# A change to a kernel

A Trainium2 kernel in raw Bass. Each change is traced through the code before it is run; then its result is given, and at the end why.

## The inputs

From the reference program:

~~~python
D_MODEL = 1024
BATCH = 1
SEQ = 2048
DEPTH = 1
DEC_BATCH = 8
DEC_SEQ = 4
PAST_LEN = 2048
PAGE_SIZE = 128
W_GROUP = D_MODEL // 4
D_MIX = 4 * W_GROUP
N_HEADS = 4
HEAD_DIM = W_GROUP // N_HEADS
N_IN_COLS = 9 * W_GROUP
CONV_A = 4
CONV_B = 3
RGLRU_C = 8.0
POOL_WINDOWS = (2, 4, 8, 16)
POOL_BUF = max(POOL_WINDOWS) - 1
POOL_GROUP = W_GROUP // len(POOL_WINDOWS)
D_FF = 4 * D_MODEL
Q_BLOCK = 128
SB_BIAS_INIT = -7.0
ALPHA = (2.0 * DEPTH) ** 0.25
BETA = (8.0 * DEPTH) ** -0.25
LN_EPS = 1e-5
kernel_name = "hybrid_parallel_heads_decode_step"
~~~

The reference program's inputs, by name, type and shape:

~~~text
x_prompt: float32 [1, 2048, 1024]
x_sample: float32 [8, 4, 1024]
cache_k: float32 [1, 160, 128, 4, 64]
cache_v: float32 [1, 160, 128, 4, 64]
state_rglru_h: float32 [1, 8, 256]
state_conv_a: float32 [1, 8, 3, 256]
state_conv_b: float32 [1, 8, 2, 256]
state_pool: float32 [1, 8, 15, 256]
page_table: int32 [8, 16]
ln_in_g: float32 [1024]
ln_in_b: float32 [1024]
w_in: float32 [1, 1024, 2304]
conv_a_w: float32 [1, 4, 256]
conv_a_b: float32 [1, 256]
lru_wa: float32 [1, 4, 64, 64]
lru_ba: float32 [1, 256]
lru_wx: float32 [1, 4, 64, 64]
lru_bx: float32 [1, 256]
lru_lambda: float32 [1, 256]
conv_b_w: float32 [1, 3, 256]
sb_bias: float32 [1, 4]
pool_w: float32 [1, 4, 64, 64]
pool_scale: float32 [1, 256]
w_out: float32 [1, 1024, 1024]
ln1_g: float32 [1, 1024]
ln1_b: float32 [1, 1024]
w_ff1: float32 [1, 1024, 4096]
w_ff2: float32 [1, 4096, 1024]
ln2_g: float32 [1, 1024]
ln2_b: float32 [1, 1024]
~~~

## The kernel

This version passes the check below. Parts that the changes do not touch are left out, as marked.

~~~python
from contextlib import ExitStack, contextmanager
import numpy as np
import concourse.bass as bass
from concourse import mybir
F32 = mybir.dt.float32
F32R = mybir.dt.float32r
I32 = mybir.dt.int32
ACT = mybir.ActivationFunctionType
ALU = mybir.AluOpType
P = 128
D = 1024
KT = D // P
SEQ = 2048
DECB, DECT = 8, 4
SMP = DECB * DECT
TOK = SEQ + SMP
BLK = 416
NB = TOK // BLK
ROW = 104
NR = BLK // ROW
NC_IN = 18
# ... lines 22 to 35 left out
HD = 64
NH = 4
PAGE = 128
NPG = 16
PAST = NPG * PAGE
# ... lines 41 to 44 left out
CHW = 512
# ... lines 46 to 48 left out
BUFA, BUFB, BUFP = 3, 2, 15
WINDOWS = (2, 4, 8, 16)
FAR = -1e30
XA, GA, XB, GB, GC, Q, K, V, XP = range(9)
# ... lines 53 to 60 left out
CONST_ALL = 16 * 18
# ... lines 62 to 101 left out
SETS = [(c, h, a) for c in range(CH) for h in range(NH) for a in range(c, -1, -1)]
N_SETS, N_UNITS = len(SETS), 4 * len(SETS)
FIRST = [SETS.index((c, h, c)) for c in range(CH) for h in range(NH)]
FINAL = [SETS.index((c, h, 0)) for c in range(CH) for h in range(NH)]
ALONE = 20
SLOTS = N_UNITS + 4
SHARE = (50, 50, SLOTS - ALONE - 100)
SLOT_AT = {}
for _b, _n in enumerate(SHARE):
    for _j in range(_n):
        SLOT_AT[base_of(_b) + 8 + _j] = ALONE + sum(SHARE[:_b]) + _j
ROWS2 = (1, 2, 4, 6)
# ... lines 114 to 130 stand in the diff
LASTW = SEQ - (NB - 1) * BLK
# ... lines 132 to 142 stand in the diff
    return v, i, CHW if a < c else (i + 1) * P, a == c
def build(nc, x_all, w_all, pvec, lnp, rows2, gates_a, gates_x, poolw, sbh, sbr, masks, ident_d, ck, cv, ptab,
          st_h, st_a, st_b, st_p, y_out, kv_out, so_out):
    ctx = ExitStack()
    with ctx:
        def sb(name, shape, dt=F32, stack=ctx):
            return stack.enter_context(nc.sbuf_tensor(name, shape, dt))
# ... lines 150 to 157 left out
        wh = sb("w_hi", [P, 2, KT * P], F32R)
        wl = sb("w_lo", [P, 2, KT * P], F32R)
# ... lines 160 to 172 left out
        lam = sb("lam", [P, 2, 8])
        so = sb("so", [P, 2, SO_N])
        above = sb("above_diagonal", [P, P], F32R)
# ... lines 176 to 277 stand in the diff
        s_xin, s_t1st = [sem("xin_in_a"), sem("xin_in_b")], [sem("x1_stored_a"), sem("x1_stored_b")]
        s_ve, s_std, s_nmr = sem("var_made"), sem("std_made"), sem("nmr_made")
        s_nat = sem("tile_normalised")
        s_bt = sem("back_transposed")
        s_xh, s_xl = sem("x_hi_made"), sem("x_lo_made")
        s_pst, s_ev1 = sem("proj_step_done"), sem("proj_evacuated")
        s_stg = [sem(f"stage_stored{n}") for n in range(STG)]
# ... lines 285 to 290 left out
        s_axc, s_agp, s_agev, s_aact, s_amade = sem("a_conv_made"), sem("a_gates_done"), sem("a_gates_evacuated"), sem("a_act_done"), sem("ya_made")
        s_bmade = sem("yb_made")
        s_dmean, s_dgp, s_dev = sem("d_mean_made"), sem("d_product_done"), sem("yd_made")
        s_mst = [sem("ya_stored"), sem("yb_stored"), sem("yd_stored")]
        s_lam = sem("lambda_step")
        s_sodone = sem("states_collected")
        s_bm = sem("bmask_made")
        s_pt = sem("page_table_in")
# ... lines 299 to 308 left out
        s_tri, s_sel = sem("triangle_made"), sem("triangle_rounded")
# ... lines 310 to 322 left out
        s_row, s_out, s_so = sem("row_scaled"), sem("y_stored"), sem("state_stored")
# ... lines 324 to 343 left out
            def up(self, ins):
                ins.then_inc(self.sem, 1)
                self.n += 1
            def sync(self):
                wait_apart(self.eng, self.sem, self.base + self.n)
# ... lines 349 to 361 left out
        def _(sp):
# ... lines 363 to 366 left out
            def load_raw(p):
                if p >= 2:
                    sp.wait_ge(s_wl, p - 1)
                sp.dma_start(raw[:, p % 2, :], w_all[AT[PORD[p]] if p < NC_IN else p]).then_inc(s_raw[p % 2], 16)
            def load_rows(b):
                if b >= 2:
                    sp.wait_ge(s_bt, (b - 1) * KT)
                for j in range(NR):
                    at = b * BLK + j * ROW
                    sp.dma_start(x_rows(b)[0:ROW, j, :], x_all[at:at + ROW]).then_inc(s_xin[b % 2], 16)
            def store_x1(b, k):
                sp.wait_ge(s_xfa, b * 4 + k // 2 + 1)
                sp.wait_ge(s_xfd, b * 4 + k // 2 + 1)
                sp.dma_start(x1_d[k:k + 2, :, b * BLK:(b + 1) * BLK].rearrange("k p t -> p k t"), xf[:, k % 4:k % 4 + 2, :]).then_inc(s_t1st[k // 2 % 2], 16)
            def store_stage(j):
                p, b = P_STEPS[j]
                g, c = PORD[p]
                dst = kv_out[2 * (g == V) + c] if g in (K, V) else proj_d[AT[g, c]]
                sp.wait_ge(s_ev1, j + 1)
                sp.dma_start(dst[:, b * BLK:(b + 1) * BLK], stage[:, j % STG, :]).then_inc(s_stg[j % STG], 16)
# ... lines 387 to 398 left out
            for b in range(NB):
# ... lines 400 to 410 left out
                if b == 0:
                    load_raw(4)
                    load_raw(5)
                if b:
                    store_stage(b * GRP - 1)
            sp.wait_ge(s_mzero, 1)
            for c in range(2):
                for n, src in enumerate((gates_a, gates_x, poolw)):
# ... lines 419 to 446 stand in the diff
                for half in range(2):
# ... lines 448 to 453 stand in the diff
                for half in range(2):
# ... lines 455 to 460 stand in the diff
            def attention(tau):
                if tau % 4 == 0 and tau // 4 < N_SETS:
                    load_v(tau // 4)
                if tau % 4 == 3 and (tau + 5) // 4 < N_SETS:
                    load_k((tau + 5) // 4)
                if tau % 4 == 2 and (tau + 6) // 4 in FIRST:
                    load_q(FIRST.index((tau + 6) // 4))
                if tau % 4 == 3 and (tau - 7) // 4 in FINAL:
                    w = FINAL.index((tau - 7) // 4)
                    c, h = divmod(w, NH)
                    sp.wait_ge(s_yc, w + 1)
                    sp.dma_start(y_d[4 + h // 2, HD * (h % 2):HD * (h % 2) + HD, c * CHW:(c + 1) * CHW], ych[:, :]).then_inc(s_yc_st, 16)
            def cols(b):
                return slice(b * BLK, (b + 1) * BLK)
            def load_x1(b):
                if b:
                    sp.wait_ge(s_fev, (b - 1) * FT + KT)
                sp.dma_start(xr[:, :, :], x1_d[:, :, cols(b)].rearrange("k p t -> p k t")).then_inc(s_x1in, 16)
            def load_y(b):
                if b:
                    sp.wait_ge(s_bt, NB * KT + b * KT)
                if b > 1:
                    sp.wait_ge(s_out, 16 * NR * (b - 1))
                if b == NB - 1:
                    sp.wait_ge(s_glo, SUNITS)
                for k in (0, 6):
                    w = 4 if k == 0 else 2
                    sp.dma_start(yin[:, k:k + w, :], y_d[k:k + w, :, cols(b)].rearrange("k p t -> p k t")).then_inc(s_yin, 16)
            def load_y_attention(b):
                sp.wait_ge(s_yc_st, 16 * NEED[b])
                if b == NB - 1:
                    sp.wait_ge(s_yst, 32)
                sp.dma_start(yin[:, 4:6, :], y_d[4:6, :, cols(b)].rearrange("k p t -> p k t")).then_inc(s_yin2, 16)
# ... lines 494 to 496 left out
            def sample_inputs():
                sp.wait_ge(s_yc_st, 16 * CH * NH)
                sp.wait_ge(s_pt, 16)
                for c in range(2):
                    for n, src in enumerate((proj_d[AT[Q, c]], kv_out[c], kv_out[2 + c])):
                        sp.dma_start(kqs[:, 2 * n + c, :], src[:, SEQ:TOK]).then_inc(s_kqs, 16)
            def sample_pages(u):
                if u == 0:
# ... lines 505 to 522 stand in the diff
                    if r == 9:
                        for u in range(0, RING, 2):
                            sample_pages(u)
# ... lines 526 to 543 left out
                if b == 3:
                    if r == 0:
                        sample_inputs()
                    if r == 51:
                        sp.wait_ge(s_yse, 4)
                        for c in range(2):
                            sp.dma_start(y_d[4 + c, :, SEQ:TOK], ycs[:, c, :]).then_inc(s_yst, 16)
            for half, made, n in ((0, s_row, (NB - 1) * NR), (1, s_row2, 0)):
                for j in range(NR):
                    at = (NB - 1) * BLK + j * ROW
                    sp.wait_ge(made, n + j + 1)
                    sp.dma_start(y_out[at:at + ROW, half * 512:half * 512 + 512], nat3[0:ROW, j, half * 512:half * 512 + 512]).then_inc(s_out, 16)
            sp.wait_ge(s_out, 16 * NR * (NB + 1))
        @block.tensor
        def _(pe):
            def turn_back(b, k):
                if k == 0:
                    pe.wait_ge(s_nat, NR * (b + 1))
                if k >= 4 or b:
                    pe.wait_ge(s_xfd if k % 2 else s_xfa, b * 4 + (k - 4) // 2 + 1)
                for j in range(NR):
# ... lines 565 to 571 stand in the diff
                    pe.wait_ge(s_ev1, j - 2)
                out = PS[:, j % 3, 0:BLK]
# ... lines 574 to 579 stand in the diff
                    ins = pe.matmul(out, w_l, x_hi(b)[:, k, :], start=False, stop=(k == KT - 1))
                ins.then_inc(s_pst, 1)
            pe.wait_ge(s_const, 32)
            for k in range(KT):
                turn_back(0, k)
            for b in range(NB):
                for p in range(GRP):
# ... lines 587 to 590 left out
            def a_gates(n):
                pe.wait_ge(s_axc, n + 1)
                for what in (0, 1):
                    if n:
                        pe.wait_ge(s_agev, 2 * n - 1 + what)
                    pe.matmul(PS[:, 6 + what, 0:BLK], gsel[:, n // NB, what, :], axc[:, n % 2, :], start=True, stop=True).then_inc(s_agp, 1)
            def d_product(n):
                pe.wait_ge(s_dmean, n + 1)
# ... lines 599 to 615 stand in the diff
                    pe.wait_ge(s_klo, v + 1)
                    if v in FIRST:
                        pe.wait_ge(s_qlo, FIRST.index(v) + 1)
# ... lines 619 to 621 left out
                q = qs[:, (c * NH + h) % 2, i * P:(i + 1) * P]
# ... lines 623 to 653 left out
            def attention(tau):
                if tau < N_UNITS:
                    scores(tau)
                if 2 <= tau < N_UNITS + 2:
                    turn(tau - 2)
                if tau % 4 == 3 and tau // 4 < N_SETS:
                    turn_v(tau // 4)
                if tau % 4 == 2 and 0 <= (tau - 6) // 4 < N_SETS:
                    weigh((tau - 6) // 4)
# ... lines 663 to 824 left out
            def norm2_row(b, j):
                if j == 0:
                    pe.wait_ge(s_fev, (b + 1) * FT)
# ... lines 828 to 835 stand in the diff
                    attention_paused(ALONE)
                    pe.wait_ge(s_oev, 4)
                    first_half(xr)
                if n == KT:
                    pe.wait_ge(s_oev, KT)
                    second_half(xr, 0)
# ... lines 842 to 865 left out
            second_half(acc, NR)
        @block.scalar
        def _(act):
            own = Tally(act, s_act)
            def split_hi(p):
# ... lines 871 to 876 stand in the diff
            def block_std(b):
                act.wait_ge(s_ve, b + 1)
                act.activation(std[0:ROW, :], var[0:ROW, :], ACT.Sqrt).then_inc(s_std, 1)
# ... lines 880 to 883 left out
            def block_back(b, ks):
                for k in ks:
                    if k % 2 == 0:
                        q = b * 4 + k // 2
                        act.wait_ge(s_bt, b * KT + k + 1)
                        if q >= 2:
                            act.wait_ge(s_t1st[q % 2], 16 * (q // 2))
                            act.wait_ge(s_xl, b * KT + k - 3)
                        act.activation(xf[:, k % 4, :], PS[:, 4 + k % 4, 0:BLK], ACT.Identity, bias=ln_gb[:, 1, k:k + 1],
                                       scale=ln_gb[:, 0, k:k + 1]).then_inc(s_xfa, 1)
# ... lines 894 to 896 left out
                    act.activation(x_hi(b)[:, k, :], xf[:, k % 4, :], ACT.Copy).then_inc(s_xh, 1)
            def put_out(j):
                act.wait_ge(s_pst, j + 1)
                if j >= STG:
                    act.wait_ge(s_stg[j % STG], 16 * (j // STG))
                act.activation(stage[:, j % STG, :], PS[:, j % 3, 0:BLK], ACT.Copy).then_inc(s_ev1, 1)
            act.wait_ge(s_const, 32)
# ... lines 904 to 926 left out
            def a_act(n):
# ... lines 928 to 931 left out
                act.activation(ar[:, :], PS[:, 6, 0:BLK], ACT.Sigmoid, bias=pv[:, c, PBA:PBA + 1]).then_inc(s_agev, 1)
                act.wait_ge(s_agp, 2 * n + 2)
                act.activation(ai[:, :], PS[:, 7, 0:BLK], ACT.Sigmoid, bias=pv[:, c, PBX:PBX + 1]).then_inc(s_agev, 1)
                wait_apart(act, s_agev, 2 * n + 1)
                act.activation(at[:, :], ar[:, :], ACT.Exp, scale=lam[:, c, 2:3])
                own.op(act.activation(ar[:, :], ar[:, :], ACT.Tanh, scale=lam[:, c, 7:8]))
                act.activation(aq[:, :], ar[:, :], ACT.Sqrt)
                act.wait_ge(s_ain[n % 2], A_IN[n])
                act.activation(ag[:, n % 2, :], ag[:, n % 2, :], ACT.Gelu_apprx_tanh).then_inc(s_aact, 1)
            def d_act(n):
                act.wait_ge(s_dgp, n + 1)
# ... lines 943 to 966 stand in the diff
                    act.wait_ge(s_z, 4 * FIRST[w - 1])
                act.activation(qs[:, w % 2, :], qst[:, :], ACT.Copy).then_inc(s_qhi, 1)
            def round_k(v):
                act.wait_ge(s_kin2, 32 * (v + 1))
                if v >= 2:
                    act.wait_ge(s_z, 4 * (v - 1))
                act.activation(khl[:, v % 2, 0, :], kst[:, :], ACT.Copy).then_inc(s_khi, 1)
            def round_v(v):
# ... lines 975 to 977 left out
                act.activation(vhl[:, :, 0:HD], PS[:, 4, 0:4 * HD].rearrange("p (j d) -> p j d", d=HD), ACT.Copy).then_inc(s_vhi, 1)
            def sigmoids(t):
# ... lines 980 to 988 left out
                act.activation(nP[:, t % 6, 0:w], PS[:, 6, 0:w], ACT.Sigmoid, scale=-HD ** -0.5, bias=nbias_h[:, h:h + 1]).then_inc(s_sn, 1)
# ... lines 990 to 997 left out
            def low_part(w):
# ... lines 999 to 1001 left out
                act.activation(ytm[:, :], PS[HD:P, 3, :], ACT.Copy).then_inc(s_ylow, 1)
            def attention(tau):
                if 2 <= tau < N_UNITS + 2:
                    round_w(tau - 2)
                if tau < N_UNITS:
                    sigmoids(tau)
                if tau % 4 == 1 and (tau + 3) // 4 in FIRST:
                    round_q(FIRST.index((tau + 3) // 4))
                if tau % 4 == 2 and (tau + 2) // 4 < N_SETS:
                    round_k((tau + 2) // 4)
                if tau % 4 == 3 and tau // 4 < N_SETS:
                    round_v(tau // 4)
                if tau % 4 == 2 and (tau - 6) // 4 in FINAL:
                    low_part(FINAL.index((tau - 6) // 4))
# ... lines 1016 to 1033 left out
            def split_y(b, g):
                k = KORD[2 * g]
                act.wait_ge(s_yin2 if k == 4 else s_yin, 16 * (b + 1) if k == 4 else 32 * (b + 1))
                if b:
                    if g < 3:
                        act.wait_ge(s_afree, (b - 1) * 3 + g + 1)
                    else:
                        act.wait_ge(s_step, base_of(b - 1) + 56)
                act.activation(ah[:, k:k + 2, :], yin[:, k:k + 2, :], ACT.Copy).then_inc(s_yh, 1)
# ... lines 1043 to 1069 left out
            def norm1_back(b, ks):
                for k in ks:
                    if k % 2 == 0:
                        act.wait_ge(s_bt, (NB + b) * KT + k + 1)
                        act.activation(xr[:, k, :], PS[:, 4 + k % 4, 0:BLK], ACT.Identity, bias=ln_gb[:, 3, k:k + 1],
                                       scale=ln_gb[:, 2, k:k + 1]).then_inc(s_xfa, 1)
# ... lines 1076 to 1081 left out
            def z_low(e):
# ... lines 1083 to 1088 left out
                half = e % 2
                w = SMP if e < 2 else CHW
                at_ = half * SMP if e < 2 else 0
                act.activation(zlow[HD * half:HD * half + HD, 0:w], PS[HD - HD * half:P - HD * half, 3, at_:at_ + w], ACT.Copy).then_inc(s_zlow, 1)
            def sample_sigmoids(c):
# ... lines 1094 to 1097 left out
                act.activation(nS[:, cols], zS[:, 0:w], ACT.Sigmoid, bias=nbias_h[:, NH:NH + 1], scale=-HD ** -0.5).then_inc(s_sns, 1)
            def pages_hi(u):
# ... lines 1100 to 1107 left out
                act.activation(ghl[:, u % 2, 0, :], src, ACT.Copy).then_inc(s_ghi, 1)
# ... lines 1109 to 1115 left out
            def sample_rows(b):
# ... lines 1117 to 1119 left out
                act.activation(yrow[:, b % 2, :], PS[0:32, 3 + 3 * (b % 2), 0:2 * P], ACT.Copy).then_inc(s_yrow, 1)
            def sample(r):
                if r == K_AT - 1:
                    act.wait_ge(s_vnt, 1)
                    act.activation(vnw[:, 0, :], PS[0:SMP, 4, 0:2 * P], ACT.Copy).then_inc(s_vnh, 1)
# ... lines 1125 to 1136 left out
                    sample_w_hi(r - (K_AT + 19))
                for m in range(2 * (r - V_AT), 2 * (r - V_AT) + 2):
                    if 0 <= m < 32:
# ... lines 1140 to 1151 stand in the diff
                    split_y(b + 1, 3)
                if n and step_at(n - 1)[0] == "up":
                    hidden(n - 1)
# ... lines 1155 to 1183 left out
        def _(dve):
            own = Tally(dve, s_dve)
            def split_lo(p):
                dve.wait_ge(s_wh, p + 1)
                dve.tensor_tensor(wp_lo(p), raw[:, p % 2, :], wp_hi(p).bitcast(F32), ALU.subtract).then_inc(s_wl, 1)
# ... lines 1189 to 1296 left out
            def a_conv(n):
                c, b = divmod(n, NB)
                x = ax[:, n % 2, :]
                dve.wait_ge(s_ain[n % 2], A_IN[n])
                if b == 0:
                    op(dve.memset(x[:, 0:BUFA], 0.0))
                if n >= 2:
                    dve.wait_ge(s_agp, 2 * n - 2)
                conv(axc[:, n % 2, :], x, b, c, PCW, 4, BUFA, pv[:, c, PCB:PCB + 1])
                if b == NB - 1:
                    collect(c, SO_A, x, BUFA)
                dve.sem_inc(s_axc, 1)
            def a_rest(n):
# ... lines 1310 to 1329 left out
            def b_mix(n):
# ... lines 1331 to 1343 left out
                if n:
                    dve.wait_ge(s_mst[1], 16 * n)
                conv(bo, bu, b, c, PBW, 3, BUFB, 0.0)
                dve.tensor_tensor(bo[:, :], bo[:, :], bg[:, :], ALU.mult).then_inc(s_bmade, 1)
            def d_mix(n):
# ... lines 1349 to 1374 left out
                for rows, t in ((low, d1), (high, d2)):
                    own.up(dve.scalar_tensor_tensor(out=d5[rows, 0:n0], in0=t[rows, BUFP:BUFP + n0], scalar=pv[rows, c, PINV:PINV + 1],
                                                    in1=x[rows, BUFP:BUFP + n0], op0=ALU.mult, op1=ALU.subtract))
                    if b == NB - 1:
                        own.up(dve.scalar_tensor_tensor(out=d5[rows, n0:BLK].rearrange("p (b t) -> p b t", b=DECB),
                                                        in0=ext_at(t, BUFP)[rows][:, :, BUFP:], scalar=pv[rows, c, PINV:PINV + 1],
                                                        in1=ext_at(x, BUFP)[rows][:, :, BUFP:], op0=ALU.mult, op1=ALU.subtract))
                own.sync()
                if b == 0:
                    for rows, t in ((low, d1), (high, d2)):
                        own.up(dve.tensor_tensor(d5[rows, 0:16], t[rows, BUFP:BUFP + 16], mask[rows, DECT + 16 * c:DECT + 16 * c + 16],
                                                 ALU.mult))
# ... lines 1387 to 1406 stand in the diff
            def round_k(v):
                dve.wait_ge(s_khi, v + 1)
                dve.tensor_tensor(khl[:, v % 2, 1, :], kst[:, :], khl[:, v % 2, 0, :].bitcast(F32), ALU.subtract).then_inc(s_klo, 1)
            def round_v(v):
                dve.wait_ge(s_vhi, v + 1)
                dve.tensor_tensor(vhl[:, :, HD:P], PS[:, 4, 0:4 * HD].rearrange("p (j d) -> p j d", d=HD), vhl[:, :, 0:HD].bitcast(F32),
                                  ALU.subtract).then_inc(s_vlo, 1)
            def scan(t):
                v, i, w, top = unit(t)
                dve.wait_ge(s_sn, t + 1)
                dve.wait_ge(s_car, t + 1)
                n_t = nP[:, t % 6, :]
                dve.tensor_tensor_scan(rev(n_t[:, 0:w]), rev(n_t[:, 0:w]), rev(n_t[:, 0:w]), n_t[:, w:w + 1], ALU.mult,
                                       ALU.bypass).then_inc(s_scan2, 1)
            def mult(t):
                v, i, w, top = unit(t)
                dve.wait_ge(s_scan2, t + 1)
                dve.tensor_tensor(sP[:, t % 3, 0:w], sP[:, t % 3, 0:w], nP[:, t % 6, 1:w + 1], ALU.mult).then_inc(s_w, 1)
            def round_w(t):
# ... lines 1426 to 1428 left out
                dve.tensor_tensor(wtl[:, 0:nj, i * P:(i + 1) * P], PS[:, 5 + 2 * (t % 2), 0:w].rearrange("p (j q) -> p j q", q=P),
                                  wth[:, 0:nj, i * P:(i + 1) * P].bitcast(F32), ALU.subtract).then_inc(s_wtl, 1)
            def head(w):
# ... lines 1432 to 1434 left out
                dve.tensor_tensor(ych[:, :], ytm[:, :], PS[0:HD, 3, :], ALU.add).then_inc(s_yc, 1)
            def attention(tau):
                if 1 <= tau < N_UNITS + 1:
                    mult(tau - 1)
                if 2 <= tau < N_UNITS + 2:
                    round_w(tau - 2)
                if tau % 4 == 1 and (tau + 3) // 4 in FIRST:
                    round_q(FIRST.index((tau + 3) // 4))
                if tau % 4 == 2 and (tau + 2) // 4 < N_SETS:
                    round_k((tau + 2) // 4)
                if tau % 4 == 3 and tau // 4 < N_SETS:
                    round_v(tau // 4)
                if tau % 4 == 3 and (tau - 7) // 4 in FINAL:
                    head(FINAL.index((tau - 7) // 4))
            def lo_ahead(n):
                if n >= N_STEPS:
                    return
                dve.wait_ge(s_wh, n + (NC_IN + 1))
                dve.tensor_tensor(w_lo(n), raw[:, n % 2, :], w_hi(n).bitcast(F32), ALU.subtract).then_inc(s_wl, 1)
# ... lines 1454 to 1474 left out
            def split_y(b, g):
                k = KORD[2 * g]
                dve.wait_ge(s_yh, b * 4 + g + 1)
                dve.tensor_tensor(al[:, k:k + 2, :], yin[:, k:k + 2, :], ah[:, k:k + 2, :].bitcast(F32), ALU.subtract).then_inc(s_yl, 1)
# ... lines 1479 to 1562 left out
            def sample_new(part):
# ... lines 1564 to 1570 left out
                def q_rows(half, h):
# ... lines 1572 to 1588 left out
            def z_add(e):
                half = e % 2
# ... lines 1591 to 1597 left out
            def pages_lo(u):
                dve.wait_ge(s_ghi, u + 1)
                src = PS[:, 4 + 2 * (u % 2):6 + 2 * (u % 2), :].rearrange("p a b -> p (a b)") if u < 32 else pg[:, u % RING, :]
                dve.tensor_tensor(ghl[:, u % 2, 1, :], src, ghl[:, u % 2, 0, :].bitcast(F32), ALU.subtract).then_inc(s_glo, 1)
            def sample_scan(k):
# ... lines 1603 to 1614 left out
                dve.tensor_tensor(sS[:, first:last], sS[:, first:last], nS[:, first + 1:last + 1], ALU.mult).then_inc(s_ws, 1)
            def sample_w_lo(k):
# ... lines 1617 to 1621 left out
                dve.tensor_tensor(wsp[:, t:t + 4, :, 16:32], PS[:, 4 + 2 * (k % 2), :].rearrange("p (j b r) -> p j b r", b=DECB, r=16),
                                  wsp[:, t:t + 4, :, 0:16].bitcast(F32), ALU.subtract).then_inc(s_wsl, 1)
            def sample_result():
                dve.wait_ge(s_ysel, DECB)
                for h in range(NH):
# ... lines 1627 to 1629 left out
                    dve.tensor_copy(ycs[rows, h // 2, :].rearrange("p (b t) -> p b t", b=DECB), src).then_inc(s_yse, 1)
            def sample(r):
# ... lines 1632 to 1645 left out
                    sample_w_lo(r - (K_AT + 19))
                for m in range(2 * (r - V_AT), 2 * (r - V_AT) + 2):
                    if 0 <= m < 32:
# ... lines 1649 to 1662 stand in the diff
                if 0 <= b < NB - 1 and r == 56:
                    split_y(b + 1, 3)
                if n and step_at(n - 1)[0] != "up":
                    result(n - 1)
                if 1 <= tau < N_UNITS + 1:
                    scan(tau - 1)
# ... lines 1669 to 1697 left out
        def _(pool):
# ... lines 1699 to 1714 left out
            def stored(g, c, b):
                for d in range(max(0, b - 1), b + 1):
                    j = P_AT[P_OF[g, c], d]
                    pool.wait_ge(s_stg[j % STG], 16 * (j // STG + 1))
# ... lines 1719 to 1862 left out
~~~

## The check

Each version is built for the chip and then run in the instruction-level simulator with its race detector on. The run must end, and the outputs must be finite and agree with the reference within bounds. A version can fail by a data race, a semaphore race, a deadlock, NaN or inf, wrong values, a read of memory that it has not written, or a refusal by the build. The simulator fills memory that was never written with NaN and refuses most reads of bytes that still belong to an earlier tile. The race detector takes semaphore waits and drains, with what follows from them, as order. Queue order serves between TensorE's matmuls and transposes, except in the row-tile case below; on another engine it does not order a compute instruction's write after an earlier compute instruction's read, whatever the distance. It also counts as data races, when nothing orders them, two engines on one PSUM bank and 32-partition quadrant, reads included; two matmuls from different row tiles of one tiling mode into one bank and quadrant; and two Pool instructions in which different Q7 cores both read or both write the same 16 partitions, the cores being counted from each operand's start partition. A wait on an engine's compute instruction covers its earlier compute instructions. Most reads of SBUF or PSUM bytes last written under another tensor's name are refused, padding included.

## Change 1, to the kernel above

~~~diff
--- before.py
+++ after.py
@@ -114,17 +114,24 @@
 KORD = (0, 1, 2, 3, 6, 7, 4, 5)
 NEED = (4, 8, 12, 16, 16)
 GRP = 4
-P_STEPS = [(p, b) for b in range(NB) for p in range(GRP)] + [(p, b) for p in range(GRP, NC_IN) for b in range(NB)]
+FIN = NC_IN - GRP
+P_STEPS = [(p, b) for b in range(NB) for p in range(GRP)]
+P_STEPS += [(p, b) for p in range(GRP, FIN) for b in range(NB)]
+P_STEPS += [(p, b) for b in range(NB) for p in range(FIN, NC_IN)]
 N_P = len(P_STEPS)
 P_AT = {pb: j for j, pb in enumerate(P_STEPS)}
+FIN_AT = P_AT[FIN, 0]
 STG = 4
 STORES = [16 * len(range(u, N_P, STG)) for u in range(STG)]
 PORD = [(XA, 0), (GA, 0), (XA, 1), (GA, 1), (XB, 0), (GC, 0), (GB, 0), (XP, 0), (XB, 1), (GC, 1), (GB, 1), (XP, 1)] + [
     (g, c) for g in (K, V, Q) for c in (0, 1)]
 P_OF = {gc: p for p, gc in enumerate(PORD)}
 A_AT = {21 + 3 * n: n for n in range(2 * NB)}
-B_AT = {j: n for n, j in enumerate((37, 40, 43, 46, 49, 57, 59, 61, 63, 65))}
-D_AT = {j: n for n, j in enumerate((52, 54, 56, 58, 60, 64, 66, 68, 70, 72))}
+B_AT = {j: n for n, j in enumerate((37, 40, 43, 46, 49, 55, 57, 59, 61, 63))}
+D_AT = {j: n for n, j in enumerate((50, 52, 54, 56, 58, 60, 62, 64, 66, 68))}
+SPLIT = {16: 4, 17: 5, 24: 6, 29: 7, 34: 8, 39: 9, 44: 10, 49: 11, 54: 12, 59: 13, 60: 14, 62: 15, 64: 16, 69: 17, 86: 18, 88: 19}
+SLOT_OF = {14: 2, 15: 3, 16: 0, 17: 1, 18: 2, 19: 0}
+FREED = {4: 0, 5: 1, 14: 2, 15: 3, 16: 12, 17: 13, 18: 14, 19: 16}
 A_IN = [16 * (2 * (n // 2 + 1) + 2 * len([m for m in range(n % 2, n + 1, 2) if m % NB == NB - 1])) for n in range(2 * NB)]
 B_IN = [16 * (3 * (n + 1) + (n + 1) // NB) for n in range(2 * NB)]
 D_IN = [16 * (n // 2 + 1 + 2 * len([m for m in range(n % 2, n + 1, 2) if m % NB == NB - 1])) for n in range(2 * NB)]
@@ -132,11 +139,14 @@
 SUNITS = 2 * 4 * DECB
 K_AT, V_AT = 10, 33
 def p_slot(p):
-    return p if p < GRP else p % 2
+    return p if p < GRP else SLOT_OF.get(p, p % 2)
 def last_p_step(p):
     return P_AT[p, NB - 1]
 def freed_by(p):
-    return p - GRP if p < GRP + 2 else p - 2
+    return FREED.get(p, p - 2)
+def p_taus(j, half):
+    tau = 2 * (j - 80) + 1 + half
+    return [tau] if 0 <= tau < ALONE else []
 def unit(t):
     v, i = divmod(t, 4)
     c, h, a = SETS[v]
@@ -176,102 +186,107 @@
         ident_r = sb("ident_r", [P, P], F32R)
         bmask = sb("bmask", [P, DECB, DECT])
         with ExitStack() as e1:
-            xha = sb("x_hi", [P, NB - 1, KT, BLK], F32R, e1)
-            xla = sb("x_lo", [P, NB - 1, KT, BLK], F32R, e1)
+            xlate = sb("x_late", [P, NB - 2, 2, KT, BLK], F32R, e1)
             stage = sb("stage", [P, STG, BLK], F32, e1)
-            with ExitStack() as e:
-                xhb = sb("x_hi_last", [P, KT, BLK], F32R, e)
-                xlb = sb("x_lo_last", [P, KT, BLK], F32R, e)
-                with ExitStack() as f:
-                    whp = sb("w_hi_p", [P, 2, KT * P], F32R, f)
-                    wlp = sb("w_lo_p", [P, 2, KT * P], F32R, f)
-                    rows_a = sb("rows_a", [P, NR, D], F32, f)
-                    xf = sb("x_full", [P, 4, BLK], F32, f)
-                with ExitStack() as f:
-                    ax = sb("a_x", [P, 2, LASTW + BUFA + DECB * (BUFA + DECT)], F32, f)
-                    ag = sb("a_gate", [P, 2, BLK], F32, f)
-                    axc = sb("a_conv", [P, 2, BLK], F32, f)
-                    ar = sb("a_r", [P, BLK], F32, f)
-                    ai = sb("a_i", [P, BLK], F32, f)
-                    aq = sb("a_root", [P, BLK], F32, f)
-                    at = sb("a_t", [P, BLK], F32, f)
-                    ah_ = sb("a_state", [P, 2, BLK], F32, f)
-                    bx = sb("b_x", [P, BUFB + BLK], F32, f)
-                    bc = sb("b_c", [P, BUFB + BLK], F32, f)
-                    bg = sb("b_gate", [P, BLK], F32, f)
-                    bu = sb("b_u", [P, LASTW + BUFB + DECB * (BUFB + DECT)], F32, f)
-                    bo = sb("b_out", [P, BLK], F32, f)
-                    dx = sb("d_x", [P, 2, LASTW + BUFP + DECB * (BUFP + DECT)], F32, f)
-                    d1 = sb("d_sum_a", [P, LASTW + BUFP + DECB * (BUFP + DECT)], F32, f)
-                    d2 = sb("d_sum_b", [P, LASTW + BUFP + DECB * (BUFP + DECT)], F32, f)
-                    d5 = sb("d_mean", [P, BLK], F32, f)
-                    d6 = sb("d_out", [P, BLK], F32, f)
-            with ExitStack() as e:
-                rows_b = sb("rows_b", [P, NR, D], F32, e)
-                tri = sb("tri", [P, P], F32, e)
+            xearly = sb("x_early", [P, 2, 2, KT, BLK], F32R, e1)
+            with ExitStack() as f:
+                whp = [sb("w_hi_2", [P, KT * P], F32R, f)]
+                wlp = [sb("w_lo_2", [P, KT * P], F32R, f)]
+                whp.append(sb("w_hi_3", [P, KT * P], F32R, f))
+                wlp.append(sb("w_lo_3", [P, KT * P], F32R, f))
+                rows_a = sb("rows_a", [P, NR, D], F32, f)
+                xf = sb("x_full", [P, 4, BLK], F32, f)
+            with ExitStack() as f:
+                ax = sb("a_x", [P, 2, LASTW + BUFA + DECB * (BUFA + DECT)], F32, f)
+                ag = sb("a_gate", [P, 2, BLK], F32, f)
+                axc = sb("a_conv", [P, 2, BLK], F32, f)
+                ar = sb("a_r", [P, BLK], F32, f)
+                ai = sb("a_i", [P, BLK], F32, f)
+                aq = sb("a_root", [P, BLK], F32, f)
+                at = sb("a_t", [P, BLK], F32, f)
+                ah_ = sb("a_state", [P, 2, BLK], F32, f)
+                bx = sb("b_x", [P, BUFB + BLK], F32, f)
+                bc = sb("b_c", [P, BUFB + BLK], F32, f)
+                bg = sb("b_gate", [P, BLK], F32, f)
+                bu = sb("b_u", [P, LASTW + BUFB + DECB * (BUFB + DECT)], F32, f)
+                bo = sb("b_out", [P, BLK], F32, f)
+                dx = sb("d_x", [P, 2, LASTW + BUFP + DECB * (BUFP + DECT)], F32, f)
+                d1 = sb("d_sum_a", [P, LASTW + BUFP + DECB * (BUFP + DECT)], F32, f)
+                d2 = sb("d_sum_b", [P, LASTW + BUFP + DECB * (BUFP + DECT)], F32, f)
+                d5 = sb("d_mean", [P, BLK], F32, f)
+                d6 = sb("d_out", [P, BLK], F32, f)
+        with ExitStack() as e1:
+            sb("x2_and_x3", [P, 2, 2, KT, BLK], F32, e1)
+            rows_b = sb("rows_b", [P, NR, D], F32, e1)
+            tri = sb("tri", [P, P], F32, e1)
         def x_hi(b):
-            return xha[:, b, :, :] if b < NB - 1 else xhb[:, :, :]
+            return xearly[:, b, 0, :, :] if b < 2 else xlate[:, b - 2, 0, :, :]
         def x_lo(b):
-            return xla[:, b, :, :] if b < NB - 1 else xlb[:, :, :]
+            return xearly[:, b, 1, :, :] if b < 2 else xlate[:, b - 2, 1, :, :]
         def x_rows(b):
             return rows_b if b % 2 else rows_a
         def wp_hi(p):
-            return wh[:, p_slot(p), :] if p_slot(p) < 2 else whp[:, p_slot(p) - 2, :]
+            if p >= NC_IN:
+                return w_hi(p - NC_IN)
+            return wh[:, p_slot(p), :] if p_slot(p) < 2 else whp[p_slot(p) - 2][:, :]
         def wp_lo(p):
-            return wl[:, p_slot(p), :] if p_slot(p) < 2 else wlp[:, p_slot(p) - 2, :]
+            if p >= NC_IN:
+                return w_lo(p - NC_IN)
+            return wl[:, p_slot(p), :] if p_slot(p) < 2 else wlp[p_slot(p) - 2][:, :]
         with ExitStack() as e:
+            ah = sb("a_hi", [P, KT, BLK], F32R, e)
+            al = sb("a_lo", [P, KT, BLK], F32R, e)
+            xr = sb("x_residual", [P, KT, BLK], F32, e)
+            acc = sb("mlp_sum", [P, KT, BLK], F32, e)
+            hh = sb("h_hi", [P, KT, BLK], F32R, e)
+            hl = sb("h_lo", [P, KT, BLK], F32R, e)
+            hf = sb("h_full", [P, 2, BLK], F32, e)
+            ptb = sb("ptb", [1, DECB * NPG], I32, e)
+            sb("behind_ptb", [P, 2 * BLK - P], F32, e)
+            with ExitStack() as e4:
+                khl = sb("k_hi_lo", [P, 2, 2, CHW], F32R, e4)
+                vst = sb("v_rows", [HD, CHW], F32, e4)
+                vhl = sb("v_hi_lo", [P, 4, P], F32R, e4)
+                qs = sb("q_hi_lo", [P, 2, CHW], F32R, e4)
+                nP = sb("n_prompt", [P, 6, CHW + 1], F32, e4)
+                sP = sb("s_prompt", [P, 3, CHW], F32, e4)
+                wth = sb("wT_hi", [P, 4, CHW], F32R, e4)
+                wtl = sb("wT_lo", [P, 4, CHW], F32R, e4)
+            with ExitStack() as e4:
+                ghl = sb("pages_hi_lo", [P, 2, 2, 4 * 2 * P], F32R, e4)
+                sS = sb("s_sample", [P, PAST + SMP], F32, e4)
+                kqs = sb("qkv_sample", [P, 6, SMP], F32, e4)
+                knw = sb("k_new_hi_lo", [P, 2, 2, SMP], F32R, e4)
+                vnw = sb("v_new_hi_lo", [SMP, 2, 2 * P], F32R, e4)
+                wnw = sb("w_new_hi_lo", [SMP, DECB, 32], F32R, e4)
+                sel = sb("row_pairs", [32, 16], F32, e4)
+                ycs = sb("ycs", [P, 2, SMP], F32, e4)
+                with ExitStack() as e5:
+                    nS = sb("n_sample", [P, PAST + SMP + 1], F32, e5)
+                    qw = sb("q_windows", [P, 2368], F32R, e5)
+                    zS = sb("z_sample", [P, CHW], F32, e5)
+                    zlow = sb("z_low_part", [P, CHW], F32, e5)
+                with ExitStack() as e5:
+                    wsp = sb("wT_sample", [P, NPG, DECB, 32], F32R, e5)
+                    yrow = sb("y_rows", [32, 2, 2 * P], F32, e5)
+            sb("x0_and_x1", [P, 2, 2, KT, BLK], F32, e)
             whc = sb("w_hi_c", [P, KT * P], F32R, e)
             wlc = sb("w_lo_c", [P, KT * P], F32R, e)
-            ah = sb("a_hi", [P, KT, BLK], F32R, e)
-            al = sb("a_lo", [P, KT, BLK], F32R, e)
-            hh = sb("h_hi", [P, KT, BLK], F32R, e)
-            hl = sb("h_lo", [P, KT, BLK], F32R, e)
-            acc = sb("mlp_sum", [P, KT, BLK], F32, e)
-            xr = sb("x_residual", [P, KT, BLK], F32, e)
-            hf = sb("h_full", [P, 2, BLK], F32, e)
             gb2 = sb("gb2", [P, 2, D], F32, e)
-            ptb = sb("ptb", [1, DECB * NPG], I32, e)
+            kst = sb("k_rows", [P, CHW], F32, e)
+            qst = sb("q_rows", [P, CHW], F32, e)
+            ytm = sb("y_low_part", [HD, CHW], F32, e)
+            ych = sb("y_head", [HD, CHW], F32, e)
             with ExitStack() as e3:
                 nat3 = sb("nat3", [P, NR, D], F32, e3)
             with ExitStack() as e3:
                 pg = sb("pages", [P, RING, 4 * 2 * P], F32, e3)
             with ExitStack() as e3:
                 yin = sb("y_block", [P, KT, BLK], F32, e3)
-                sb("behind_y", [P, NR * D - KT * BLK], F32, e3)
-                with ExitStack() as e4:
-                    kst = sb("k_rows", [P, CHW], F32, e4)
-                    khl = sb("k_hi_lo", [P, 2, 2, CHW], F32R, e4)
-                    vst = sb("v_rows", [HD, CHW], F32, e4)
-                    vhl = sb("v_hi_lo", [P, 4, P], F32R, e4)
-                    qst = sb("q_rows", [P, CHW], F32, e4)
-                    qs = sb("q_hi_lo", [P, 2, CHW], F32R, e4)
-                    nP = sb("n_prompt", [P, 6, CHW + 1], F32, e4)
-                    sP = sb("s_prompt", [P, 3, CHW], F32, e4)
-                    wth = sb("wT_hi", [P, 4, CHW], F32R, e4)
-                    wtl = sb("wT_lo", [P, 4, CHW], F32R, e4)
-                    ytm = sb("y_low_part", [HD, CHW], F32, e4)
-                    ych = sb("y_head", [HD, CHW], F32, e4)
-                with ExitStack() as e4:
-                    ghl = sb("pages_hi_lo", [P, 2, 2, 4 * 2 * P], F32R, e4)
-                    sS = sb("s_sample", [P, PAST + SMP], F32, e4)
-                    kqs = sb("qkv_sample", [P, 6, SMP], F32, e4)
-                    knw = sb("k_new_hi_lo", [P, 2, 2, SMP], F32R, e4)
-                    vnw = sb("v_new_hi_lo", [SMP, 2, 2 * P], F32R, e4)
-                    wnw = sb("w_new_hi_lo", [SMP, DECB, 32], F32R, e4)
-                    sel = sb("row_pairs", [32, 16], F32, e4)
-                    ycs = sb("ycs", [P, 2, SMP], F32, e4)
-                    with ExitStack() as e5:
-                        nS = sb("n_sample", [P, PAST + SMP + 1], F32, e5)
-                        qw = sb("q_windows", [P, 2368], F32R, e5)
-                        zS = sb("z_sample", [P, CHW], F32, e5)
-                        zlow = sb("z_low_part", [P, CHW], F32, e5)
-                    with ExitStack() as e5:
-                        wsp = sb("wT_sample", [P, NPG, DECB, 32], F32R, e5)
-                        yrow = sb("y_rows", [32, 2, 2 * P], F32, e5)
         def w_hi(n):
-            return wh[:, n % 3, :] if n % 3 < 2 else whc[:, :]
+            return wh[:, n % 3 - 1, :] if n % 3 else whc[:, :]
         def w_lo(n):
-            return wl[:, n % 3, :] if n % 3 < 2 else wlc[:, :]
+            return wl[:, n % 3 - 1, :] if n % 3 else wlc[:, :]
         s_const = sem("const_in")
         s_raw = [sem("raw_in0"), sem("raw_in1")]
         s_wh, s_wl = sem("w_hi_made"), sem("w_lo_made")
@@ -419,28 +434,17 @@
                     for h in range(2):
                         const(gsel[HD * h:HD * h + HD, c, n, HD * h:HD * h + HD], src[2 * c + h])
             assert n_const[0] == CONST_ALL
-            for j in range((NB - 1) * GRP, N_P):
-                p, b = P_STEPS[j]
-                store_stage(j)
-                if b == NB - 1 and p < 2:
-                    load_raw(p + 6)
-                if b == NB - 1 and p >= GRP and p + 4 < NC_IN + 2:
-                    load_raw(p + 4)
-            for u in range(STG):
-                sp.wait_ge(s_stg[u], STORES[u])
-            for m in s_t1st:
-                sp.wait_ge(m, 16 * NB * 2)
             def load_weights(n):
                 sp.wait_ge(s_wl, n + (NC_IN - 1))
                 sp.dma_start(raw[:, n % 2, :], w_all[tile_at(n)]).then_inc(s_raw[n % 2], 16)
-            load_weights(2)
-            load_weights(3)
-            for m in s_mst:
-                sp.wait_ge(m, 16 * 2 * NB)
-            sp.wait_ge(s_so, 16)
-            sp.dma_start(ptb[:, :], ptab).then_inc(s_pt, 16)
+            def stored(g, half, c):
+                if c < 2:
+                    for d in range(c * CHW // BLK, (c * CHW + CHW - 1) // BLK + 1):
+                        j = P_AT[P_OF[g, half], d]
+                        sp.wait_ge(s_stg[j % STG], 16 * (j // STG + 1))
             def load_q(w):
                 c, h = divmod(w, NH)
+                stored(Q, h // 2, c)
                 rows = proj_d[AT[Q, h // 2], HD * (h % 2):HD * (h % 2) + HD, c * CHW:(c + 1) * CHW]
                 if w:
                     sp.wait_ge(s_qlo, w)
@@ -448,6 +452,7 @@
                     sp.dma_start(qst[HD * half:HD * half + HD, :], rows).then_inc(s_qin, 16)
             def load_k(v):
                 c, h, a = SETS[v]
+                stored(K, h // 2, a)
                 rows = kv_out[h // 2, HD * (h % 2):HD * (h % 2) + HD, a * CHW:(a + 1) * CHW]
                 if v:
                     sp.wait_ge(s_klo, v)
@@ -455,6 +460,7 @@
                     sp.dma_start(kst[HD * half:HD * half + HD, :], rows).then_inc(s_kin2, 16)
             def load_v(v):
                 c, h, a = SETS[v]
+                stored(V, h // 2, a)
                 if v:
                     sp.wait_ge(s_vtr, v)
                 sp.dma_start(vst[:, :], kv_out[2 + h // 2, HD * (h % 2):HD * (h % 2) + HD, a * CHW:(a + 1) * CHW]).then_inc(s_vin2, 16)
@@ -505,18 +511,34 @@
                     sp.wait_ge(s_bt, NB * KT + 4 * KT)
                     sp.wait_ge(s_out, 16 * NR * 3)
                 page_loads(sp, u)
-            load_q(0)
-            load_k(0)
-            load_v(0)
-            load_q(1)
-            load_k(1)
-            load_x1(0)
-            load_y(0)
+            for j in range((NB - 1) * GRP, N_P):
+                if j == FIN_AT + 9:
+                    load_q(1)
+                    load_k(1)
+                for half in range(2):
+                    for tau in p_taus(j, half):
+                        if tau:
+                            attention(tau)
+                store_stage(j)
+                if j in SPLIT:
+                    load_raw(SPLIT[j] + 2)
+                if j == FIN_AT + 7:
+                    for m in s_mst:
+                        sp.wait_ge(m, 16 * 2 * NB)
+                    load_q(0)
+                    load_k(0)
+                    load_v(0)
+                    load_y(0)
+                if j == FIN_AT + 15:
+                    load_x1(0)
+            for u in range(STG):
+                sp.wait_ge(s_stg[u], STORES[u])
+            for m in s_t1st:
+                sp.wait_ge(m, 16 * NB * 2)
+            sp.wait_ge(s_so, 16)
+            load_y_attention(0)
+            sp.dma_start(ptb[:, :], ptab).then_inc(s_pt, 16)
             sp.dma_start(gb2[:, :, :], rows2).then_inc(s_gb, 16)
-            for tau in range(ALONE):
-                if tau:
-                    attention(tau)
-            load_y_attention(0)
             for n in range(N_STEPS):
                 b, r = divmod(n - KT, STEPS_B)
                 if b == 3:
@@ -565,7 +587,7 @@
                     ins = pe.transpose(PS[:, 4 + k % 4, j * ROW:(j + 1) * ROW], x_rows(b)[0:ROW, j, k * P:(k + 1) * P],
                                        ident[0:ROW, 0:ROW])
                 ins.then_inc(s_bt, 1)
-            def project(j):
+            def project(j, amid=()):
                 p, b = P_STEPS[j]
                 pe.wait_ge(s_wl, p + 1)
                 if j >= 3:
@@ -574,6 +596,9 @@
                 for k in range(KT):
                     if p == 0:
                         pe.wait_ge(s_xl, b * KT + k + 1)
+                    if k == KT // 2:
+                        for tau in amid:
+                            attention(tau)
                     w_h, w_l = wp_hi(p)[:, k * P:(k + 1) * P], wp_lo(p)[:, k * P:(k + 1) * P]
                     pe.matmul(out, w_h, x_hi(b)[:, k, :], start=(k == 0), stop=False)
                     pe.matmul(out, w_h, x_lo(b)[:, k, :], start=False, stop=False)
@@ -599,17 +624,6 @@
                 if n:
                     pe.wait_ge(s_dev, n)
                 pe.matmul(PS[:, 5, 0:BLK], gsel[:, n // NB, 2, :], d5[:, :], start=True, stop=True).then_inc(s_dgp, 1)
-            pe.wait_ge(s_const, CONST_ALL)
-            for j in range(NB * GRP, N_P):
-                if j - 1 in A_AT:
-                    a_gates(A_AT[j - 1])
-                if j - 2 in D_AT:
-                    d_product(D_AT[j - 2])
-                project(j)
-            pe.wait_ge(s_ev1, N_P)
-            pe.wait_ge(s_agev, 4 * NB)
-            pe.wait_ge(s_dev, 2 * NB)
-            pe.wait_ge(s_sel, 1)
             def scores(t):
                 v, i, w, top = unit(t)
                 if i == 0:
@@ -828,8 +842,20 @@
                 if j >= 2:
                     pe.wait_ge(s_row, b * NR + j - 1)
                 forward(acc, 0, j, 0)
-            for tau in range(ALONE):
-                attention(tau)
+            pe.wait_ge(s_const, CONST_ALL)
+            for j in range(NB * GRP, N_P):
+                if j - 1 in A_AT:
+                    a_gates(A_AT[j - 1])
+                if j - 2 in D_AT:
+                    d_product(D_AT[j - 2])
+                if j == FIN_AT + 9:
+                    pe.wait_ge(s_agev, 4 * NB)
+                    pe.wait_ge(s_dev, 2 * NB)
+                    pe.wait_ge(s_sel, 1)
+                for tau in p_taus(j, 0):
+                    attention(tau)
+                project(j, p_taus(j, 1))
+            pe.wait_ge(s_ev1, N_P)
             for n in range(N_STEPS):
                 b, r = divmod(n - KT, STEPS_B)
                 if n == KT - 3:
@@ -871,6 +897,8 @@
                 act.wait_ge(s_raw[p % 2], 16 * (p // 2 + 1))
                 if p >= 4:
                     act.wait_ge(s_pst, last_p_step(freed_by(p)) + 1)
+                if p == FIN:
+                    act.wait_ge(s_mst[0], 16 * 2 * NB)
                 act.activation(wp_hi(p), raw[:, p % 2, :], ACT.Copy).then_inc(s_wh, 1)
             def norm(src, dst, j, col):
                 act.activation(dst, src, ACT.Identity, bias=nmr[0:ROW, col:col + 1], scale=rstd[0:ROW, col:col + 1]).then_inc(s_nat, 1)
@@ -943,24 +971,6 @@
                 if n:
                     act.wait_ge(s_mst[2], 16 * n)
                 act.activation(d6[:, :], PS[:, 5, 0:BLK], ACT.Copy, bias=0.0, scale=pv[:, n // NB, PSC:PSC + 1]).then_inc(s_dev, 1)
-            for j in range((NB - 1) * GRP, N_P):
-                p, b = P_STEPS[j]
-                if j == NB * GRP:
-                    act.wait_ge(s_const, CONST_ALL)
-                    act.wait_ge(s_lam, 1)
-                    own.up(act.activation(lam[:, :, 1], lam[:, :, 0], ACT.Exp, scale=-1.0))
-                    act.wait_ge(s_lam, 2)
-                    own.up(act.activation(lam[:, :, 3], lam[:, :, 2], ACT.Ln))
-                    act.wait_ge(s_lam, 3)
-                put_out(j)
-                if b == NB - 1 and p < 2:
-                    split_hi(p + 4)
-                if b == NB - 1 and p >= GRP:
-                    split_hi(p + 2)
-                if j in A_AT:
-                    a_act(A_AT[j])
-                if j - 1 in D_AT:
-                    d_act(D_AT[j - 1])
             def round_q(w):
                 act.wait_ge(s_qin, 32 * (w + 1))
                 if w >= 2:
@@ -1140,12 +1150,30 @@
                         pages_hi(32 + m)
                 if r - V_AT >= 2 and (r - V_AT - 2) % 2 == 0 and (r - V_AT - 2) // 2 < DECB:
                     sample_rows((r - V_AT - 2) // 2)
-            round_q(0)
-            round_k(0)
-            for tau in range(ALONE):
-                attention(tau)
-            for g in range(4):
-                split_y(0, g)
+            for j in range((NB - 1) * GRP, N_P):
+                if j == NB * GRP:
+                    act.wait_ge(s_const, CONST_ALL)
+                    act.wait_ge(s_lam, 1)
+                    own.up(act.activation(lam[:, :, 1], lam[:, :, 0], ACT.Exp, scale=-1.0))
+                    act.wait_ge(s_lam, 2)
+                    own.up(act.activation(lam[:, :, 3], lam[:, :, 2], ACT.Ln))
+                    act.wait_ge(s_lam, 3)
+                if j == FIN_AT + 9:
+                    round_q(0)
+                    round_k(0)
+                for half in range(2):
+                    for tau in p_taus(j, half):
+                        attention(tau)
+                put_out(j)
+                if j in SPLIT:
+                    split_hi(SPLIT[j])
+                if j >= N_P - 3:
+                    split_y(0, j - (N_P - 3))
+                if j in A_AT:
+                    a_act(A_AT[j])
+                if j - 1 in D_AT:
+                    d_act(D_AT[j - 1])
+            split_y(0, 3)
             for n in range(N_STEPS + 1):
                 b, r = divmod(n - KT, STEPS_B)
                 if 0 <= b < NB - 1 and r == 56:
@@ -1387,20 +1415,6 @@
                     own.sync()
                     op(dve.tensor_tensor(d5[:, 0:16], d5[:, 0:16], x[:, BUFP:BUFP + 16], ALU.subtract))
                 dve.sem_inc(s_dmean, 1)
-            for j in range(NB * GRP + 1, N_P):
-                p, b = P_STEPS[j - 1]
-                if j in A_AT:
-                    a_conv(A_AT[j])
-                if j - 3 in A_AT:
-                    a_rest(A_AT[j - 3])
-                if j in B_AT:
-                    b_mix(B_AT[j])
-                if j in D_AT:
-                    d_mix(D_AT[j])
-                if b == NB - 1:
-                    split_lo(p + 2)
-            split_lo(NC_IN + 1)
-            dve.sem_inc(s_sodone, 1)
             def round_q(w):
                 dve.wait_ge(s_qhi, w + 1)
                 dve.tensor_tensor(qs[HD:P, w % 2, :], qst[HD:P, :], qs[HD:P, w % 2, :].bitcast(F32), ALU.subtract).then_inc(s_qlo, 1)
@@ -1649,14 +1663,31 @@
                         pages_lo(32 + m)
                 if r == V_AT + 18:
                     sample_result()
-            round_q(0)
-            round_k(0)
-            for tau in range(ALONE):
-                if 1 <= tau < N_UNITS + 1:
-                    scan(tau - 1)
-                attention(tau)
-            for g in range(4):
-                split_y(0, g)
+            for j in range(NB * GRP + 1, N_P):
+                if j in A_AT:
+                    a_conv(A_AT[j])
+                if j - 3 in A_AT:
+                    a_rest(A_AT[j - 3])
+                if j in B_AT:
+                    b_mix(B_AT[j])
+                if j in D_AT:
+                    d_mix(D_AT[j])
+                if j == FIN_AT:
+                    own.sync()
+                    dve.sem_inc(s_sodone, 1)
+                if j - 1 in SPLIT:
+                    split_lo(SPLIT[j - 1])
+                if j == FIN_AT + 9:
+                    round_q(0)
+                    round_k(0)
+                for half in range(2):
+                    for tau in p_taus(j, half):
+                        if tau:
+                            scan(tau - 1)
+                        attention(tau)
+                if j >= N_P - 3:
+                    split_y(0, j - (N_P - 3))
+            split_y(0, 3)
             for n in range(N_STEPS + 1):
                 tau = SLOT_AT.get(n, -1)
                 b, r = divmod(n - KT, STEPS_B)
~~~

### Trace

1. Hunks in order.
   - Schedule: `P_STEPS` makes p=14..17 block-major. New `B_AT`, `D_AT`, `SPLIT`, `SLOT_OF`, `FREED`, `p_taus`.
   - SBUF: `xlate`, `xearly`, split `whp`/`wlp`, and a new order for the later buffers. `w_hi`/`w_lo` rotate by one.
   - SP: the waits on `s_stg`, `s_t1st`, `s_mst`, `s_so` move. `stored` is added. Loads of q, k, v, y and x1 go inside the j loop.
   - PE: `amid` attention inside `project`.
   - ACT: a wait on `s_mst[0]` at p=14. Attention and `split_y` enter the j loop.
   - DVE: the same, with `own.sync()` before `s_sodone`.

2. Step numbers. j=0..19 as before; p=4..13 takes j=20..69; `FIN_AT`=70; then j=70+4b+(p-14), so `N_P`=90. `p_taus`: j=79 half 1 gives tau 0; j=80 gives 1,2; j=84 gives 9,10; j=89 gives 19 only (20 is rejected). All of 0..19 occur once on each engine, and SP skips 0 because its loads are explicit.

3. Layout, in bytes from the start of the union. First group: `xlate` 3x26624=79872, `stage` to 86528, `xearly` to 139776, the four weight tiles to 156160, `rows_a` to 172544, `xf` to 179200. The mixer buffers add 40832 with their starts aligned to 32 bytes, ending at 180608. Second group: `rows_b` at 53248..69632 and `tri` to 70144, over block 4 of `xlate`. The old `xhb`/`xlb` started under the same `rows_b`, so that relation is unchanged.

4. Third group: `ah`,`al` 0..26624 (x2), `xr`,`acc` to 53248 (x3), `hh`,`hl` to 79872 (x4), `hf` to 83200, `ptb` to 83712, pad to 86528. The attention set sums to 51224 and the sample set to 51268, both under the reserved 53248 over x0/x1. Then `whc`,`wlc` to 147968, `gb2` to 156160, `kst`,`qst`,`ytm`,`ych` to 164352, `nat3` to 180736. The peak grows by 128 bytes. The persistent total is partly left out and cannot be formed.

5. Do p=14,15 overwrite live mixer bytes? Slots 2 and 3 cover offsets 0..16384 past 139776: `ax`,`ag`,`axc`,`ar`,`ai`,`aq` and part of `at`, all of the A mixer. `act.wait_ge(s_mst[0], 16 * 2 * NB)` demands all ten ya stores. The last follows `a_rest(9)`, which follows gates, activations and conv. DVE's `split_lo(14)` waits `s_wh`. Ordered.

6. Can that wait deadlock at j=60? `a_rest(9)` runs at DVE j=51. SP at j=60 sits in `load_raw(16)` for `s_wl`>=15, but every mixer source (p<=11) is stored by j=59. DVE reaches `split_lo(14)` at j=61 after b_mix 8, whose GB input is j=53. The Pool's order is left out; nothing printed makes it wait on later stores.

7. Other splits. p=16 (slot 0) frees on p=12, last step 64, done at ACT j=64. p=17 frees on 13 at 69. p=18 goes to `whc`, exactly the bytes of `w_hi_2`, and frees on 14, last step 86. p=19 is `w_hi(1)`=`wh` slot 0, freed by 16 at 88. DVE makes them at j=65, 70, 87, 89, the first two before PE needs `s_wl`>=18 at j=73. Tile n=2 now uses `wh` slot 1, last read by p=17 at j=89. ACT has passed `put_out(89)` before the n loop, and `lo_ahead` waits `s_wh`.

8. Raw loads: `load_raw(20)` at 86 waits `s_wl`>=19, the same count as `load_weights(2)`; `load_raw(21)` at 88 waits 20. They read `w_all[20]` and `[21]`. `tile_at` is left out, but p=18,19 were already fetched as n=0,1 by plain index.

9. Are q, k, v loaded before they are written? `load_q(0)` after j=77: Q half 0 blocks 0,1 are j=72,76. V is 70,74 and K is p=12, j=60,61. `load_q` for w=2 at tau 2 (j=80) needs 73,77; w=4 at tau 10 (j=84) needs blocks 1,2, up to j=80; V of a=1 at tau 16 needs 78. Each has a `stored` wait on an already issued store. The skip for c>=2 is harmless: set 12 is first loaded after the full `s_stg` wait. Each stage semaphore has one store in flight, since `put_out` waits for the previous one.

10. Destinations of those loads. `vst` lies over x0, whose last reader is j=73 (x1's is 77), and `store_stage(77)` waits `s_ev1`>=78. `kst`..`ych` and `yin` cover A, B and D mixer buffers including `d5`; SP waits all three `s_mst` at 160. The last yd store follows `s_dev`, hence PE's read of `d5`. `qs`,`khl` are written at ACT j=79 after pst>=79.

11. `load_x1(0)` at j=85 now precedes the `s_t1st` waits. Does a DRAM race appear? `block_back` waits `s_t1st[q % 2]` >= 16*(q//2); q=4 and 5 require 32 on each, all four block-0 stores. SP then waits `s_ev1`>=86, a later ACT instruction. Order follows transitively. `xr` covers x3 hi, whose last step is 85, also covered.

12. `split_y` at j=87,88,89 writes `ah`/`al` over x2 (j=78..81), after `put_out(87)`. `yin` parts 0..3 and 6,7 are loaded at 77. g=3 waits `s_yin2`, from a load SP issues only after all `STORES`. This also closes `hf` over stage slots 0,1: the up steps follow g=3. `ptb` and `gb2` are loaded after the same waits.

13. Mutual waits. SP j=79: `load_q(1)` needs DVE `round_q(0)`, which needs ACT `round_q(0)` ahead of `put_out(79)`. No cycle. PE runs tau_b amid `project(j)`, and ACT takes both taus before `put_out(j)`; PE needs only `s_ev1`>=j-2. SP at j=83 waits `s_yc` for head 0, from DVE tau 7, with stage slot 3 not needed until 87. DVE `split_y` at 87 waits on ACT after PE's project(87), whose attention(16) needs only DVE work already queued earlier.

14. PSUM: projection uses banks 0..2; the printed attention readers use 3..7. `d_product` and `a_gates` used 5..7, and PE waits `s_agev`>=20 and `s_dev`>=10 at j=79. Accumulation groups interleave in different banks, and the Trainium skill's PSUM page makes the written-bits clearing per bank and quadrant, so `amid` leaves the open group intact.

15. `s_sodone` at j=70 follows D_AT's last 68 and `own.sync()`. Sample buffers overlay a shifted attention set; `sample_inputs` waits on all heads, while other waits are left out.

16. Forecast: no printed line fails. The riskiest new access is `load_x1(0)` ahead of the `s_t1st` waits, closed by `block_back`'s waits and `s_ev1`. What remains is in the left-out Pool, carry and sample lines. A pass is expected.

Verdict before the run: it passes the check (chance of passing: 80 in 100).

### Result

The version passed the check. It also gave the right result on a Trainium2 chip.

## Why change 1 passed

A near version read memory that it had not written, or went out of bounds:

~~~text
RuntimeError: Attempt to read data for sbuf tensor w_hi_c (id: 90) accessed memory that's potentially conflicting with
  - w_hi_2 (line 159, 
~~~

From that version to this one:

~~~diff
--- before.py
+++ after.py
@@ -227,6 +227,10 @@
             return rows_b if b % 2 else rows_a
         def wp_hi(p):
+            if p >= NC_IN:
+                return w_hi(p - NC_IN)
             return wh[:, p_slot(p), :] if p_slot(p) < 2 else whp[p_slot(p) - 2][:, :]
         def wp_lo(p):
+            if p >= NC_IN:
+                return w_lo(p - NC_IN)
             return wl[:, p_slot(p), :] if p_slot(p) < 2 else wlp[p_slot(p) - 2][:, :]
         with ExitStack() as e:
~~~

The easiest place to break was the first output-projection weight tile. It is split as `p=18` and read later as tile `n=0`.

`SLOT_OF` gives 18 slot 2, which is `whp[0]`, the tensor `w_hi_2`. The later layout puts `whc` ("w_hi_c") at the same offset: 86528 + 53248 = 139776 bytes from the start of the union. The values would be in the right bytes, but the check refuses most reads of bytes "last written under another tensor's name".

`if p >= NC_IN: return w_hi(p - NC_IN)` closes this. `w_hi(0)` is `whc[:, :]`, so ACT writes, DVE reads (subtracting it from `raw`) and TensorE reads one name. The same branch in `wp_lo` keeps `wlc` against `w_lo_2`. Tile 19 was safe either way: slot 0 and `w_hi(1)` are both `wh[:, 0, :]`.

The near version lacks exactly these two branches. Its message names a read of `w_hi_c` conflicting with `w_hi_2`. The reading instruction is not named; likely it is a TensorE matmul of step 0. The rule comes from the check and the message, not from a page about the chip. What the near version does on a chip was not run.

Reuse of the bytes is ordered too: `FREED` maps 18 to 14, whose last step is 86, and ACT splits 18 after `put_out(86)`.

The trace in hindsight. The forecast was right.

Step 7 came closest to the deciding place: "p=18 goes to `whc`, exactly the bytes of `w_hi_2`". It had the right destination and the right bytes, but never tested the name rule, and step 1 omits the new branches in `wp_hi` and `wp_lo`. Step 16 named `load_x1(0)` as the riskiest access instead. Its closure holds: both `s_t1st` semaphores reach 32 before ACT gets past block 1.

Step 6 rested on left-out Pool order, step 8 on the left-out `tile_at`, step 15 on left-out sample waits, and step 4 could not form the persistent total. The pass settles these for build and simulator; the correct run on the chip supports the values there.

To carry over. When a prefetched tile is written through one accessor and read through another after the SBUF layout is re-cut, check that both return the same tensor name, not only the same bytes; this checker refuses most such reads otherwise.
